# A change to a kernel

A Trainium2 kernel in Tile. Each change is traced through the code before it is run; then its result is given, and at the end why.

## The reference

~~~python
import numpy as np
def setup_inputs():
    batch, seq, dim = 32, 1024, 2048
    return {
        "grad_output": np.random.randn(batch, seq, dim).astype(np.float32),
    }
def reference(grad_output: np.ndarray) -> np.ndarray:
    return np.sum(grad_output, axis=(0, 1)).astype(np.float32)
import numpy as _np_drawn
_drawn = setup_inputs
def setup_inputs():
    _np_drawn.random.seed(23049383)
    return _drawn()
~~~

## The kernel

This version passes the check below.

~~~python
from contextlib import ExitStack
import concourse.bass as bass
import concourse.tile as tile
from concourse import mybir
from concourse._compat import with_exitstack
P = 128
ROWS = 8
RING = 3
FOLDS = (3, 3, 3)
PAIR = 2
SINGLE = (2, 1)
PLACES = (0, 3, 8, 11, 6, 13, 14)
N = 512
HALF = 256
@with_exitstack
def kernel_body(
    ctx: ExitStack,
    tc: tile.TileContext,
    grad_output: bass.AP,
    out: bass.AP,
):
    nc = tc.nc
    fp32 = mybir.dt.float32
    D = out.shape[-1]
    flat = grad_output.rearrange("b s d -> (b s) d")
    R = flat.shape[0]
    G = P // 4
    W = ROWS * D
    tail_rows = sum(FOLDS) + PAIR + sum(SINGLE) + 1
    n_bulk = R // P // ROWS - (1 + tail_rows) // ROWS
    c1, c2 = 2 * N, 2 * N + 2 * HALF
    assert R % (P * ROWS) == 0 and tail_rows == 2 * ROWS - 1 and n_bulk % RING == 0
    assert D == c2 + 2 * HALF
    add = mybir.AluOpType.add
    def sb(name, cols):
        return nc.alloc_sbuf_tensor(name, [P, cols], fp32).ap()
    def ps(name):
        return nc.alloc_psum_tensor(name, [P, N], fp32).ap()
    ring = sb("ring", RING * W)
    sumrow = sb("sumrow", D)
    ones = sb("ones", P)
    zero = sb("zero", N)
    warm = sb("warm", 8)
    res1 = ring[:, (n_bulk - 1) % RING * W :][:, :N]
    res = ring[:, (n_bulk - 1) % RING * W + N :][:, : D - c1]
    acc1, acc2, acc3 = ps("acc1"), ps("acc2"), ps("acc3")
    ends = (c1, c2, D)
    sem = nc.alloc_semaphore
    full = [sem(f"full{s}") for s in range(RING)]
    fold_in = [sem(f"fold_in{k}") for k in range(len(FOLDS))]
    pair_in, paired = sem("pair_in"), sem("paired")
    summed, moved = sem("summed"), sem("moved")
    single_in = [sem(f"single_in{k}") for k in range(len(SINGLE))]
    part_in = [sem(f"part_in{k}") for k in range(3)]
    part_done = [sem(f"part_done{k}") for k in range(3)]
    part_res = [sem(f"part_res{k}") for k in range(3)]
    cons, folded, free, taken = sem("cons"), sem("folded"), sem("free"), sem("taken")
    stored, warm_in, first_in = sem("stored"), sem("warm_in"), sem("first_in")
    def wait(engine, semaphore, value):
        engine.wait_ge(semaphore, value).then_inc(semaphore, -value)
    def slot(s, r0, r1):
        return ring[:, s * W + r0 * D : s * W + r1 * D]
    row = 0
    def load(dst, m, semaphore):
        nonlocal row
        src = flat[row : row + m * P]
        row += m * P
        if m > 1:
            src = src.rearrange("(p m) d -> p (m d)", p=P)
        return nc.sync.dma_start(out=dst, in_=src).then_inc(semaphore, 16)
    tc.no_tile_sem_insts.add(load(sumrow[:], 1, first_in).ins.name)
    for i in range(RING):
        tc.no_tile_sem_insts.add(load(slot(i, 0, ROWS), ROWS, full[i]).ins.name)
    tc.close()
    tc.compile()
    for i in range(RING, n_bulk):
        nc.sync.wait_ge(free, i - RING + 2)
        load(slot(i % RING, 0, ROWS), ROWS, full[i % RING])
    sizes = FOLDS + (PAIR,) + SINGLE
    tail = []
    for k, semaphore in enumerate(fold_in + [pair_in] + single_in):
        s, q = divmod(PLACES[k], ROWS)
        if q == 0:
            nc.sync.wait_ge(free, n_bulk - RING + 2 + s)
        s = (n_bulk + s) % RING
        assert q + sizes[k] <= ROWS
        load(slot(s, q, q + sizes[k]), sizes[k], semaphore)
        tail.append(slot(s, q, q + sizes[k]))
    s, q = divmod(PLACES[-1], ROWS)
    last = slot((n_bulk + s) % RING, q, q + 1)
    for semaphore, c0, c in zip(part_in, (0,) + ends, ends):
        nc.sync.dma_start(out=last[:, c0:c], in_=flat[row:, c0:c]).then_inc(semaphore, 16)
    wait(nc.sync, free, 1 + n_bulk)
    nc.vector.memset(ones[:], 1.0).then_inc(warm_in, 1)
    nc.vector.memset(zero[:], 0.0).then_inc(cons, 1)
    def fold(rows, m):
        while m > 2:
            h = m // 2
            nc.vector.tensor_tensor(
                out=rows[:, : h * D], in0=rows[:, : h * D],
                in1=rows[:, (m - h) * D : m * D], op=add,
            )
            nc.vector.drain()
            m -= h
        wait(nc.vector, taken, 1)
        nc.vector.tensor_tensor(
            out=sumrow[:], in0=rows[:, :D], in1=rows[:, D : 2 * D], op=add
        ).then_inc(folded, 1)
    wait(nc.vector, first_in, 16)
    nc.vector.sem_inc(folded, 1)
    with nc.vector.Fori(0, n_bulk // RING):
        for s in range(RING):
            wait(nc.vector, full[s], 16)
            fold(slot(s, 0, ROWS), ROWS)
    for k, rows in enumerate(tail[: len(FOLDS)]):
        wait(nc.vector, fold_in[k], 16)
        fold(rows, FOLDS[k])
    pair = tail[len(FOLDS)]
    wait(nc.vector, pair_in, 16)
    nc.vector.tensor_tensor(
        out=pair[:, :D], in0=pair[:, :D], in1=pair[:, D:], op=add
    ).then_inc(paired, 1)
    wait(nc.vector, taken, 1)
    wait(nc.vector, summed, 1)
    nc.vector.tensor_copy(
        out=acc3[: 2 * G, :HALF], in_=acc2[: 2 * G, HALF:]
    ).then_inc(moved, 1)
    wait(nc.tensor, cons, 1)
    for sums, m in (acc1, P), (acc2, 2 * G):
        nc.tensor.matmul(
            sums[:m, :], lhsT=ones[:, :m], rhs=zero[:, :], start=True, stop=False,
            skip_group_check=True,
        )
    def matmul(sums, g, rhs, stop=False):
        return nc.tensor.matmul(
            sums[g * G : (g + 1) * G, :], lhsT=ones[:, :G], rhs=rhs, start=False,
            stop=stop, tile_position=(0, g * G), skip_group_check=True,
        )
    def sum_row(row):
        for h in range(2):
            matmul(acc1, 2 + h, row[:, h * N : (h + 1) * N])
        halves = row[:, c1:].rearrange("p (k h x) -> p h k x", k=2, x=HALF)
        for h in range(2):
            ins = matmul(acc2, h, halves[:, h, :, :])
        return ins
    def filler():
        nc.tensor.matmul(
            acc3[:, :], lhsT=ones[:], rhs=zero[:], start=True, stop=False,
            skip_group_check=True,
        )
    with nc.tensor.Fori(0, 1 + n_bulk):
        wait(nc.tensor, folded, 1)
        nc.tensor.sem_inc(free, 1)
        sum_row(sumrow).then_inc(taken, 1)
    with nc.tensor.Fori(0, len(FOLDS)):
        for _ in range(3):
            filler()
        wait(nc.tensor, folded, 1)
        sum_row(sumrow).then_inc(taken, 1)
    wait(nc.tensor, single_in[0], 16)
    for q in range(SINGLE[0]):
        sum_row(tail[-2][:, q * D : (q + 1) * D])
    wait(nc.tensor, paired, 1)
    sum_row(pair[:, :D])
    wait(nc.tensor, single_in[1], 16)
    sum_row(tail[-1]).then_inc(summed, 1)
    wait(nc.tensor, part_in[0], 16)
    for h in range(2):
        ins = matmul(acc1, 2 + h, last[:, h * N : (h + 1) * N], stop=True)
    ins.then_inc(part_done[0], 1)
    wait(nc.tensor, moved, 1)
    for k, sums in (1, acc2[:, :HALF]), (2, acc3[:, :HALF]):
        wait(nc.tensor, part_in[k], 16)
        for h in range(2):
            c0 = ends[k - 1] + h * HALF
            ins = matmul(sums, h, last[:, c0 : c0 + HALF], stop=True)
        ins.then_inc(part_done[k], 2)
    wait(nc.scalar, warm_in, 1)
    nc.scalar.copy(out=warm[:], in_=ones[:, :8])
    wait(nc.scalar, part_done[0], 1)
    nc.scalar.copy(out=res1[2 * G :, :], in_=acc1[2 * G :, :]).then_inc(part_res[0], 1)
    for k in (1, 2):
        c0 = ends[k - 1] - c1
        sums = (acc2, acc3)[k - 1]
        wait(nc.vector, part_done[k], 1)
        nc.vector.tensor_copy(
            out=res[:1, c0 : c0 + HALF], in_=sums[:1, :HALF]
        ).then_inc(part_res[k], 1)
        wait(nc.scalar, part_done[k], 1)
        nc.scalar.copy(
            out=res[:1, c0 + HALF : c0 + 2 * HALF], in_=sums[G : G + 1, :HALF]
        ).then_inc(part_res[k], 1)
    wait(nc.sync, part_res[0], 1)
    nc.sync.dma_start(
        out=out[:c1].rearrange("(g x) -> g x", x=N), in_=res1[2 * G :: G, :]
    ).then_inc(stored, 16)
    for k in (1, 2):
        c0, c = ends[k - 1], 2 * HALF
        wait(nc.sync, part_res[k], 2)
        nc.sync.dma_start(
            out=out[c0 : c0 + c].rearrange("(g x) -> g x", g=1),
            in_=res[:1, c0 - c1 : c0 - c1 + c],
        ).then_inc(stored, 16)
    wait(nc.sync, stored, 48)
_INS = ['grad_output']
_OUTS = [((2048,), 'float32')]
def kernel(**inputs):
    import numpy as _np
    import concourse.bacc as _bacc
    import concourse.tile as _tile
    from concourse import mybir as _mybir
    from concourse.bass_utils import run_bass_kernel_spmd as _run
    nc = _bacc.Bacc("TRN2", target_bir_lowering=False, num_devices=1)
    arrays, args = {}, []
    for name in _INS:
        a = _np.ascontiguousarray(inputs[name])
        if a.dtype.kind in "iu":
            a = a.astype(_np.int64)
        arrays[f"in_{name}_dram"] = a
        args.append(nc.dram_tensor(f"in_{name}_dram", a.shape, _mybir.dt.from_np(a.dtype), kind="ExternalInput").ap())
    for i, (shape, dtype) in enumerate(_OUTS):
        dt = _mybir.dt.from_np(_np.dtype(dtype))
        args.append(nc.dram_tensor(f"out_{i}_dram", shape, dt, kind="ExternalOutput").ap())
    with _tile.TileContext(nc) as tc:
        kernel_body(tc, *args)
    r = _run(nc, [arrays], core_ids=[0])
    got = tuple(r.results[0][f"out_{i}_dram"] for i in range(len(_OUTS)))
    return got[0]
~~~

## The check

Each version is built for the chip and then run in the instruction-level simulator with its race detector on. The run must end, and the outputs must be finite and agree with the reference within bounds. A version can fail by a data race, a semaphore race, a deadlock, NaN or inf, wrong values, a read of memory that it has not written, or a refusal by the build. The simulator fills memory that was never written with NaN and refuses most reads of bytes that still belong to an earlier tile. Tile gives a tile its slot at its first write; tiles of one tag take their slots in the order in which the code first writes them, while other ready work may be reordered; a deadlock over slots is found when the kernel is built.

## Change 1, to the kernel above

~~~diff
--- before.py
+++ after.py
@@ -4,14 +4,13 @@
 from concourse import mybir
 from concourse._compat import with_exitstack
 P = 128
+X = 256
 ROWS = 8
 RING = 3
 FOLDS = (3, 3, 3)
 PAIR = 2
 SINGLE = (2, 1)
 PLACES = (0, 3, 8, 11, 6, 13, 14)
-N = 512
-HALF = 256
 @with_exitstack
 def kernel_body(
     ctx: ExitStack,
@@ -28,9 +27,11 @@
     W = ROWS * D
     tail_rows = sum(FOLDS) + PAIR + sum(SINGLE) + 1
     n_bulk = R // P // ROWS - (1 + tail_rows) // ROWS
-    c1, c2 = 2 * N, 2 * N + 2 * HALF
+    N = 2 * X
+    c1 = 4 * X
+    ends = (c1, c1 + N, D)
     assert R % (P * ROWS) == 0 and tail_rows == 2 * ROWS - 1 and n_bulk % RING == 0
-    assert D == c2 + 2 * HALF
+    assert D == c1 + 2 * N
     add = mybir.AluOpType.add
     def sb(name, cols):
         return nc.alloc_sbuf_tensor(name, [P, cols], fp32).ap()
@@ -41,10 +42,9 @@
     ones = sb("ones", P)
     zero = sb("zero", N)
     warm = sb("warm", 8)
-    res1 = ring[:, (n_bulk - 1) % RING * W :][:, :N]
-    res = ring[:, (n_bulk - 1) % RING * W + N :][:, : D - c1]
-    acc1, acc2, acc3 = ps("acc1"), ps("acc2"), ps("acc3")
-    ends = (c1, c2, D)
+    res1 = ring[:, (n_bulk - 1) % RING * W :][:, :X]
+    res = ring[:, (n_bulk - 1) % RING * W + X :][:, : D - c1]
+    acc, acc2 = ps("acc"), ps("acc2")
     sem = nc.alloc_semaphore
     full = [sem(f"full{s}") for s in range(RING)]
     fold_in = [sem(f"fold_in{k}") for k in range(len(FOLDS))]
@@ -53,7 +53,7 @@
     single_in = [sem(f"single_in{k}") for k in range(len(SINGLE))]
     part_in = [sem(f"part_in{k}") for k in range(3)]
     part_done = [sem(f"part_done{k}") for k in range(3)]
-    part_res = [sem(f"part_res{k}") for k in range(3)]
+    left_res, right_res = sem("left_res"), sem("right_res")
     cons, folded, free, taken = sem("cons"), sem("folded"), sem("free"), sem("taken")
     stored, warm_in, first_in = sem("stored"), sem("warm_in"), sem("first_in")
     def wait(engine, semaphore, value):
@@ -121,14 +121,10 @@
         out=pair[:, :D], in0=pair[:, :D], in1=pair[:, D:], op=add
     ).then_inc(paired, 1)
     wait(nc.vector, taken, 1)
-    wait(nc.vector, summed, 1)
-    nc.vector.tensor_copy(
-        out=acc3[: 2 * G, :HALF], in_=acc2[: 2 * G, HALF:]
-    ).then_inc(moved, 1)
     wait(nc.tensor, cons, 1)
-    for sums, m in (acc1, P), (acc2, 2 * G):
+    def clear(sums):
         nc.tensor.matmul(
-            sums[:m, :], lhsT=ones[:, :m], rhs=zero[:, :], start=True, stop=False,
+            sums[:, :], lhsT=ones[:], rhs=zero[:], start=True, stop=False,
             skip_group_check=True,
         )
     def matmul(sums, g, rhs, stop=False):
@@ -136,25 +132,20 @@
             sums[g * G : (g + 1) * G, :], lhsT=ones[:, :G], rhs=rhs, start=False,
             stop=stop, tile_position=(0, g * G), skip_group_check=True,
         )
+    def groups(row):
+        return row.rearrange("p (k g x) -> p g k x", k=2, x=X)
     def sum_row(row):
-        for h in range(2):
-            matmul(acc1, 2 + h, row[:, h * N : (h + 1) * N])
-        halves = row[:, c1:].rearrange("p (k h x) -> p h k x", k=2, x=HALF)
-        for h in range(2):
-            ins = matmul(acc2, h, halves[:, h, :, :])
+        for g in range(4):
+            ins = matmul(acc, g, groups(row)[:, g, :, :])
         return ins
-    def filler():
-        nc.tensor.matmul(
-            acc3[:, :], lhsT=ones[:], rhs=zero[:], start=True, stop=False,
-            skip_group_check=True,
-        )
+    clear(acc)
     with nc.tensor.Fori(0, 1 + n_bulk):
         wait(nc.tensor, folded, 1)
         nc.tensor.sem_inc(free, 1)
         sum_row(sumrow).then_inc(taken, 1)
     with nc.tensor.Fori(0, len(FOLDS)):
         for _ in range(3):
-            filler()
+            clear(acc2)
         wait(nc.tensor, folded, 1)
         sum_row(sumrow).then_inc(taken, 1)
     wait(nc.tensor, single_in[0], 16)
@@ -165,43 +156,39 @@
     wait(nc.tensor, single_in[1], 16)
     sum_row(tail[-1]).then_inc(summed, 1)
     wait(nc.tensor, part_in[0], 16)
-    for h in range(2):
-        ins = matmul(acc1, 2 + h, last[:, h * N : (h + 1) * N], stop=True)
+    for g in range(4):
+        ins = matmul(acc[:, :X], g, groups(last)[:, g, 0, :], stop=True)
     ins.then_inc(part_done[0], 1)
     wait(nc.tensor, moved, 1)
-    for k, sums in (1, acc2[:, :HALF]), (2, acc3[:, :HALF]):
+    for k in (1, 2):
         wait(nc.tensor, part_in[k], 16)
-        for h in range(2):
-            c0 = ends[k - 1] + h * HALF
-            ins = matmul(sums, h, last[:, c0 : c0 + HALF], stop=True)
+        for g in (2 * k - 2, 2 * k - 1):
+            ins = matmul(acc2[:, :X], g, groups(last)[:, g, 1, :], stop=True)
         ins.then_inc(part_done[k], 2)
     wait(nc.scalar, warm_in, 1)
     nc.scalar.copy(out=warm[:], in_=ones[:, :8])
+    wait(nc.scalar, summed, 1)
+    nc.scalar.copy(out=acc2[:, :X], in_=acc[:, X:]).then_inc(moved, 1)
     wait(nc.scalar, part_done[0], 1)
-    nc.scalar.copy(out=res1[2 * G :, :], in_=acc1[2 * G :, :]).then_inc(part_res[0], 1)
+    nc.scalar.copy(out=res1[:, :], in_=acc[:, :X]).then_inc(left_res, 1)
     for k in (1, 2):
-        c0 = ends[k - 1] - c1
-        sums = (acc2, acc3)[k - 1]
-        wait(nc.vector, part_done[k], 1)
-        nc.vector.tensor_copy(
-            out=res[:1, c0 : c0 + HALF], in_=sums[:1, :HALF]
-        ).then_inc(part_res[k], 1)
-        wait(nc.scalar, part_done[k], 1)
-        nc.scalar.copy(
-            out=res[:1, c0 + HALF : c0 + 2 * HALF], in_=sums[G : G + 1, :HALF]
-        ).then_inc(part_res[k], 1)
-    wait(nc.sync, part_res[0], 1)
+        for g, engine, copy in (
+            (2 * k - 2, nc.vector, nc.vector.tensor_copy),
+            (2 * k - 1, nc.scalar, nc.scalar.copy),
+        ):
+            wait(engine, part_done[k], 1)
+            copy(
+                out=res[:1, g * X : (g + 1) * X], in_=acc2[g * G : g * G + 1, :X]
+            ).then_inc(right_res, 1)
+    wait(nc.sync, left_res, 1)
     nc.sync.dma_start(
-        out=out[:c1].rearrange("(g x) -> g x", x=N), in_=res1[2 * G :: G, :]
+        out=out[:c1].rearrange("(g x) -> g x", x=X), in_=res1[::G, :]
     ).then_inc(stored, 16)
-    for k in (1, 2):
-        c0, c = ends[k - 1], 2 * HALF
-        wait(nc.sync, part_res[k], 2)
-        nc.sync.dma_start(
-            out=out[c0 : c0 + c].rearrange("(g x) -> g x", g=1),
-            in_=res[:1, c0 - c1 : c0 - c1 + c],
-        ).then_inc(stored, 16)
-    wait(nc.sync, stored, 48)
+    wait(nc.sync, right_res, 4)
+    nc.sync.dma_start(
+        out=out[c1:].rearrange("(g x) -> g x", g=1), in_=res[:1, :]
+    ).then_inc(stored, 16)
+    wait(nc.sync, stored, 32)
 _INS = ['grad_output']
 _OUTS = [((2048,), 'float32')]
 def kernel(**inputs):
~~~

### Trace

1. The diff, hunk by hunk.
   - Constants: `X = 256` is added. `N` becomes `2 * X` = 512, `c1 = 4 * X` = 1024, and `ends = (1024, 1536, 2048)`.
   - `res1` becomes 256 columns wide and `res` starts at offset 256. Three PSUM tensors become `acc` and `acc2`.
   - Semaphores: `part_res` is replaced by `left_res` and `right_res`.
   - Vector: its wait on `summed` and the PSUM copy are removed.
   - Tensor: `clear` replaces the opening matmuls and `filler`. `sum_row` now puts four groups into `acc`, one per 32 partitions.
   - Last row: the left part goes into `acc[:, :X]`, the right parts into `acc2[:, :X]`.
   - Scalar: waits on `summed`, copies `acc[:, X:]` to `acc2[:, :X]`, and increments `moved`.
   - Results: `acc` goes to `res1` on all partitions, `acc2` to `res` by vector and scalar. Two stores replace three, and the final wait is 32.

2. Shapes. D = 2048, so `"p (k g x) -> p g k x"` with k=2, x=256 gives g=4. Group g takes columns 256g..256g+255 (k=0) and 1024+256g onward (k=1). `matmul(acc, g, ...)` writes partitions 32g..32g+31, 512 columns, one 2 KiB bank. For g=3 the tile position is (0, 96), which agrees with the output start 96. `acc[:, :X]` holds the left half of D and `acc[:, X:]` the right half. The layout is consistent.

3. The last row. `part_in[0]` covers columns 0..1023, which is k=0 for all g. `part_in[1]` covers 1024..1535, which is k=1, g=0,1. `part_in[2]` covers 1536..2047, which is g=2,3. The loop `(2 * k - 2, 2 * k - 1)` gives 0,1 and then 2,3, so each matmul reads landed bytes.

4. Accumulation bits. `clear(acc)` runs with `start=True` over 128 partitions and 512 columns, writing zero and setting the bits. Later matmuls use `start=False` and add. `clear(acc2)` runs nine times, all before the tail, so the bits of `acc2` are set everywhere. The Trainium skill's PSUM page states that a ScalarE write leaves the bits alone and that a following matmul without `first_mm` adds onto it where the bit is set. The moved partial sum is therefore kept, and the values are right if accesses do not collide.

5. Does the scalar write to `acc2` meet a late `clear(acc2)`? The clears precede the `sum_row(tail[-1])` matmul that increments `summed`, and matmuls complete in program order. Scalar waits on `summed`, so this is ordered.

6. Does the scalar read of `acc` meet a tensor write to the same bank? The tensor stream is:
   - `sum_row(tail[-1]).then_inc(summed, 1)`
   - `wait(nc.tensor, part_in[0], 16)`
   - four `matmul(acc[:, :X], g, ...)`
   - `ins.then_inc(part_done[0], 1)`
   - `wait(nc.tensor, moved, 1)`

   The scalar stream is `wait(nc.scalar, summed, 1)`, then `nc.scalar.copy(out=acc2[:, :X], in_=acc[:, X:]).then_inc(moved, 1)`. After `summed`, tensor needs only `part_in[0]`, which is a DMA semaphore unrelated to scalar. The wait on `moved` stands after the four matmuls. So scalar reads columns 256..511 of `acc` on all four quadrants while tensor may write columns 0..255 on all four quadrants.

7. Do disjoint columns save it? Both halves of `acc` lie in the one 2 KiB bank. The Trainium skill's PSUM page says that a TensorE write and a ScalarE read on one bank and quadrant raise `PSUM_COLLISION`, disjoint columns included, and that guarding must go by bank and quadrant rather than by address. The removed code had the copy read the `acc2` bank while tensor wrote `acc1`, and held tensor back from `acc2` and `acc3` until `moved`. The new order lost that separation.

8. Could timing close it? The `part_in` loads are issued right after `tail[-1]`'s load on the sync queue, with no wait between. While tensor works through the pair and the tail rows, the 512 KiB of `part_in[0]` can land. Tensor then goes straight on while scalar starts its copy. Even if the data came late, no semaphore orders the two.

9. The other scalar reads. `copy(out=res1, in_=acc[:, :X])` waits on `part_done[0]`, and after it tensor writes only `acc2`. Ordered.

10. `acc2` reads against the k=2 matmuls. After `part_done[1]`, vector reads partition 0 and scalar partition 32, while tensor may write partitions 64..127 of the same bank. The quadrants differ, which the PSUM page measured clean. For k=2, vector reads 64 and scalar 96, after the last matmul. These close by quadrant, unlike step 6.

11. Semaphores. `part_done[k]` rises by 2 and is taken once by vector and once by scalar. `right_res` receives four increments and sync waits for 4, so nothing partial can meet it. `left_res` is 1 and 1. `stored` gets 2 × 16 = 32. `moved` is raised once by scalar and taken once by tensor. `summed` has one waiter, scalar. `taken` is raised 1+30+3 = 34 times and consumed by 33 folds and the last vector wait.

12. Result buffers. n_bulk = 32 − 2 = 30, so (30−1)%3 = 2 puts `res1` and `res` in slot 2. The tail uses slots 0 and 1. The last fold reading slot 2 precedes `folded`, then tensor, then `part_done[0]`, then scalar. `res1` is columns 0..255 and `res` 256..1279, so they are disjoint. `res1[::G, :]` gives 4 × 256 rows for `out[:1024]`, and `res[:1, :]` gives 1024 values for the rest.

13. Deadlock. Scalar's copy needs `summed`, which tensor raises before it waits on `moved`. Vector no longer stands in that chain. No cycle.

14. Weighing. Arithmetic, shapes, bits and counts hold. The one open fault is step 6: an unordered tensor write and scalar read of the same `acc` bank in the same quadrants, present on every run because no semaphore lies between them. The forecast is that the race check reports a PSUM bank conflict between the `moved` copy and the `part_in[0]` matmuls.

Verdict before the run: it fails with a data race (chance of passing: 12 in 100).

### Result

The version failed with a data race.

~~~text
PsumBankConflict: PSUM bank conflict (core 0): Activation READ(acc) and the earlier PE WRITE(acc) both use PSUM bank 0, partitions 0-31, and nothing orders them: the earlier instruction is PE instruction #163 and engine Activation is only synchronized with PE instructions through #162.
Prior Instruction I-253 :  PE Matmult out=[dt.float32@acc_set:[[512, 32], [1, 256]]] in=[dt.float32@ring_set+28672:[[49152, 128], [1, 256]], dt.float32@ones_set:[[128, 128], [1, 32]]] start_tensor_calc=False stop_tensor_calc=True tile_size=(128, 32) tile_position=(0, 0) 
Current Instruction I-267 : ACT TensorCopy out=[dt.float32@acc2_set:[[512, 128], [1, 256]]] in=[dt.float32@acc_set+256:[[512, 128], [1, 256]]]  update:S[moved]++1
~~~

## Trying a fix

Step 6 found this fault: I-253 is the group 0 matmul into `acc[:, :X]`, PE instruction #163, and I-267 is the `moved` copy, synchronized with PE only through #162. A repair must make tensor take `moved` before its first `part_in[0]` matmul.

~~~diff
--- before.py
+++ after.py
@@ -156,9 +156,9 @@
     wait(nc.tensor, single_in[1], 16)
     sum_row(tail[-1]).then_inc(summed, 1)
+    wait(nc.tensor, moved, 1)
     wait(nc.tensor, part_in[0], 16)
     for g in range(4):
         ins = matmul(acc[:, :X], g, groups(last)[:, g, 0, :], stop=True)
     ins.then_inc(part_done[0], 1)
-    wait(nc.tensor, moved, 1)
     for k in (1, 2):
         wait(nc.tensor, part_in[k], 16)
~~~

The copy's read of `acc` now completes before any of the four last-row matmuls writes that bank, and the later `acc2` matmuls stay behind `moved` too. `summed` is raised before the wait, so no cycle arises, and `moved` is still raised and taken once. The remaining risk is a hidden fault in the concurrent `acc2` accesses, which rest on separate quadrants. Chance of passing: 90 in 100.

The patched version passed the check.

The run confirms the cause: with `wait(nc.tensor, moved, 1)` ahead of the four `acc[:, :X]` matmuls, the check passes, though the patched version was not run on a chip. The patch cures the fault, since the copy reads all four quadrants and now even the first matmul waits for it. The sentence before the run that a repair must make tensor take `moved` first was too strict: the copy could instead wait on `part_done[0]`, which stands after the four left matmuls and before tensor's wait on `moved`. It keeps the change's layout and gives up only the overlap of that copy with the left matmuls.

## Why change 1 failed

The deciding rule is the Trainium skill's PSUM page: two engines are kept apart by bank and quadrant, not by address. Before the change, separate banks protected these lines: the copy read `acc2` while tensor wrote `acc1`. A chip is exposed too: the page measures this pairing as `PSUM_COLLISION`, the reader mostly getting wrong data, when the accesses overlap in time. Not run on a chip here.

The trace in hindsight. Step 6 decided it by placing the four `acc` matmuls between `summed` and the wait on `moved`; step 7 rightly refused the escape by disjoint columns.

Step 4 is false in "all before the tail": the nine clears stand three ahead of each of the three fold sums, and those fold rows belong to `tail`; they do precede `summed`, so its conclusion holds.

The counts in steps 11 and 12 recompute: 30 bulk loads, `taken` 34 against 34, `stored` 32. The patched version keeps the quadrant-separated `acc2` reads of step 10 and passed, which supports that step under the checker only.

To carry over. When PSUM accumulators are merged into one bank, check every access by one engine, read or write, against the accesses by another engine that no semaphore orders with it, by bank and quadrant rather than by columns.
